# A change to a kernel

A Trainium2 kernel in raw Bass. Each change is traced through the code before it is run; then its result is given, and at the end why.

## The inputs

From the reference program:

~~~python
D_MODEL = 1024
BATCH = 1
SEQ = 256
DEPTH = 1
DEC_BATCH = 8
DEC_SEQ = 4
PAST_LEN = 2048
PAGE_SIZE = 128
D_MIX = D_MODEL
W_RWKV = D_MIX // 2
N_R = 64
H_R = W_RWKV // N_R
LORA_W = D_MODEL // 16
LORA_A = D_MODEL // 16
LORA_G = D_MODEL // 8
R_PROJ = 3 * W_RWKV + LORA_W + LORA_A + LORA_G
GN_EPS = 64e-5
W_GDN = D_MIX - W_RWKV
D_G = 128
H_G = W_GDN // D_G
GDN_CONV_DIM = 3 * W_GDN
CONV_W = 4
G_PROJ = GDN_CONV_DIM + W_GDN + 2 * H_G
P_TOT = R_PROJ + G_PROJ
GDN_CHUNK = 64
N_MEM = 256
H_X = 4
D_X = D_MODEL // H_X
N_EXPERTS = 32
TOP_K = 4
D_FF = D_MODEL
SWIGLU_LIMIT = 7.0
SWIGLU_ALPHA = 1.702
MOE_BLOCK = 128
RMS_EPS = 1e-6
kernel_name = 'hymba_rwkv7_gdn_memx_moe_step'
F32 = jnp.float32
~~~

The reference program's inputs, by name, type and shape:

~~~text
x_prompt: float32 [1, 256, 1024]
x_sample: float32 [8, 4, 1024]
mem_prompt: float32 [1, 256, 1024]
state_rwkv: float32 [1, 8, 8, 64, 64]
state_rwkv_shift: float32 [1, 8, 1792]
state_gdn: float32 [1, 8, 4, 128, 128]
state_gdn_conv: float32 [1, 8, 3, 1536]
cache_mem_k: float32 [1, 8, 256, 4, 256]
cache_mem_v: float32 [1, 8, 256, 4, 256]
norm_mix: float32 [1, 1024]
w_in: float32 [1, 1024, 3848]
mu_shift: float32 [1, 1792]
w0: float32 [1, 512]
w2_decay: float32 [1, 64, 512]
a0: float32 [1, 512]
a2_iclr: float32 [1, 64, 512]
g2_gate: float32 [1, 128, 512]
k_k: float32 [1, 512]
k_a: float32 [1, 512]
r_k: float32 [1, 8, 64]
lnx_w: float32 [1, 512]
lnx_b: float32 [1, 512]
conv_w: float32 [1, 4, 1536]
a_log: float32 [1, 4]
dt_bias: float32 [1, 4]
gdn_norm_w: float32 [1, 128]
w_out: float32 [1, 1024, 1024]
norm_cross: float32 [1, 1024]
norm_mem: float32 [1, 1024]
wq_x: float32 [1, 1024, 1024]
wk_x: float32 [1, 1024, 1024]
wv_x: float32 [1, 1024, 1024]
wo_x: float32 [1, 1024, 1024]
norm_ffn: float32 [1, 1024]
router_w: float32 [1, 1024, 32]
router_b: float32 [1, 32]
w1_e: float32 [1, 32, 1024, 2048]
b1_e: float32 [1, 32, 2048]
w2_e: float32 [1, 32, 1024, 1024]
b2_e: float32 [1, 32, 1024]
final_norm: float32 [1024]
~~~

## The kernel

This version passes the check below. Parts that the changes do not touch are left out, as marked.

~~~python
import math
from contextlib import ExitStack
import concourse.bass as bass
from concourse import mybir
F32 = mybir.dt.float32
I32 = mybir.dt.int32
ALU = mybir.AluOpType
ACT = mybir.ActivationFunctionType
AXX = mybir.AxisListType.X
P = 128
D = 1024
KC = D // P
TP, NB, TS = 256, 8, 4
NS = NB * TS
T = TP + NS
TILES = [(0, P), (P, P), (TP, NS)]
HR, NR = 8, 64
HG, DG = 4, 128
# ... lines 19 to 28 left out
RW = 1 + TP + NB * (1 + TS)
GW = CW - 1 + TP + NB * (CW - 1 + TS)
NM = 256
HX, DX = 4, 256
# ... lines 33 to 39 left out
class Count:
    def __init__(self, sem):
        self.sem, self.n = sem, 0
    def inc(self, ins):
        self.n += 1
        ins.then_inc(self.sem, 1)
        return self.n
    def step(self, eng, ins):
        self.inc(ins)
        eng.wait_ge(self.sem, self.n)
# ... lines 50 to 55 left out
def semaphores(nc, st, prefix):
    made = []
    def make(name):
        made.append(nc.alloc_semaphore(f"{prefix}_{name}"))
# ... lines 60 to 66 left out
        def sb(st, name, shape, dt=F32, side="left"):
            return st.enter_context(nc.sbuf_tensor(name, shape, dt, side=side))
        ps = outer.enter_context(nc.psum_tensor("ps", [P, 8, 512], F32))
        ident = sb(outer, "ident", [P, P])
# ... lines 71 to 83 left out
    def __init__(self, nc, a, outer, sb):
        self.nc, self.a, self.outer, self.sb = nc, a, outer, sb
    def start(self):
        sem = semaphores(self.nc, self.outer, "ah")
# ... lines 88 to 121 left out
    st = ExitStack()
# ... lines 123 to 153 left out
    m.be = sb(st, "be", [P, NCR * PAIRS, CR])
# ... lines 155 to 166 left out
    keep = semaphores(nc, st, "mx")
# ... lines 168 to 171 left out
    m.stage_in, m.sst_in = (semaphores(nc, states, "st")(n) for n in ("stage_in", "sst_in"))
# ... lines 173 to 187 left out
S_BE, S_G, S_GC, S_NEG, S_EG, S_KT, S_GL, S_X, S_Y, S_U, S_DT, S_AL = range(12)
# ... lines 189 to 191 left out
    def __init__(self, kind, i, group, at, n):
        self.kind, self.i, self.group, self.at, self.n = kind, i, group, at, n
# ... lines 194 to 212 left out
        sem = semaphores(nc, st, "in")
        lvl, tri, tr64, tr4, stri, head64, blk4, bm4 = m.lvl, m.tri, m.tr64, m.tr4, m.stri, m.head64, m.blk4, m.bm4
        vec, sc, xm = m.vec, m.sc, m.xm
        hT = m.yT
# ... lines 217 to 250 left out
        pr = sb(st, "pr", [P, 4, RW])
# ... lines 252 to 279 left out
        a_done, a_t, sq_ready, ss_done, root, sg_t = (sem(n) for n in ("a", "a_t", "sq", "ss", "root", "sg_t"))
# ... lines 281 to 285 left out
        th_v, sq, sqd, gss, groot, inv_ok, spread, n_ok, zth = (
            sem(n) for n in ("th_v", "gsq", "sqd", "gss", "groot", "inv_ok", "spread", "n_ok", "zth"))
# ... lines 288 to 960 left out
def over(ap, n, at=1):
    v = ap.unsqueeze(at)
    shape = list(v.shape)
    shape[at] = n
    return v.broadcast_to(shape)
class Inversion:
    def __init__(self, nc, ps, ident, m, sem, flats, own, mb, gmx, tinv, tinvg):
        NGR, U, LV = 3, 8, 6
# ... lines 969 to 974 left out
        t_ok = [sem(f"t_ok{g}") for g in range(NGR)]
        x_done, x_ok = [sem(f"x_done{g}") for g in range(NGR)], [sem(f"x_ok{g}") for g in range(NGR)]
        z_done, z_ok = [sem(f"z_done{g}") for g in range(NGR)], [sem(f"z_ok{g}") for g in range(NGR)]
        n_done, n_ok, p_done, p_ok, q_done = (sem(n) for n in ("n_done", "n_ok", "p_done", "p_ok", "q_done"))
# ... lines 979 to 1081 left out
    def __init__(self, nc, a, a_out, w, sem, ident, ps, hTm, kT, vtm):
        self.nc, self.ident, self.ps, self.hTm, self.kT, self.vtm = nc, ident, ps, hTm, kT, vtm
        self.w = w
        self.w_in = [sem(f"kv_in{j}") for j in range(self.NW)]
        self.summed, self.kept = sem("kv_sum"), sem("kv_kept")
        self.stored = [sem(f"kv_out{j}") for j in range(2)]
        self.k_out = a_out[6][0, 0].rearrange("(i p) h d -> p i h d", p=P)
        self.v_out = a_out[7][0, 0].rearrange("(i p) h d -> p i (h d)", p=P)
        self.src = [a[n][0].rearrange("(p c) n -> p c n", c=KC) for n in ("wk_x", "wv_x")]
        self.stages = [q for j in range(HX) for q in (("k", j), ("turn", j))] + [("v", j) for j in range(HX)]
        self.other = {("turn", 0): 3, ("turn", 1): 1, ("v", 1): 5}
# ... lines 1093 to 1108 left out
        before = [s for s in self.stages[:self.at(kind, j)] if self.bank(s) == self.bank((kind, j))]
# ... lines 1110 to 1146 left out
    sem = semaphores(nc, st, "sa")
# ... lines 1148 to 1175 left out
    made, masked, in_ok, ct_ok, t_done, t_ok, x_done, x_ok, z_done, z_ok = (
        sem(n) for n in ("made", "masked", "si", "ct", "t", "t_ok", "x", "x_ok", "z", "z_ok"))
    kept, picked, back = sem("kept"), sem("picked"), sem("back")
    r_ok, r0_ok, zg_ok, vm_ok, small, ug_ok, un_ok, ym, um_ok, ugm_ok = (
        sem(n) for n in ("r", "r0", "zg", "vm", "small", "ug", "un", "ym", "um", "ugm"))
# ... lines 1181 to 1486 left out
    def __init__(self, ap):
        self.ap, self.at = ap, 0
# ... lines 1489 to 1496 left out
def states_and_chunks(nc, a, out, sb, ps, ident, ones, m):
    with ExitStack() as st:
        sem = semaphores(nc, st, "pc")
# ... lines 1500 to 1581 left out
        def mask_products(dve):
            dve.wait_ge(s.back, PAIRS)
            for q in by_dve:
# ... lines 1585 to 1591 left out
                else:
                    u = PAIRS * q[1]
                    dst = mb if q[0] == "mb" else mk
                    nc.vector.tensor_tensor(dst[:, u:u + PAIRS], b.rearrange("p (u j t) -> p u j t", u=PAIRS, j=2),
                                            over(m.tr64h[:, :, :], PAIRS), ALU.mult).then_inc(v_done, 1)
# ... lines 1597 to 1599 left out
        def keep_turns(act):
            def turn(q):
                act.wait_ge(pe_done, order.index(q) + 1)
                b = ps[:, bank[q], :]
                for h in range(HG):
                    u = 4 * q[1] + h
                    if q[0] == "kt":
                        ins = nc.scalar.activation(kt[:, u, :], b[:, P * h:P * h + P], ACT.Copy,
                                                   scale=m.sc[:, S_KT, u:u + 1])
# ... lines 1609 to 1634 left out
        ks_done, w_done, o_done, s_done = (sem(n) for n in ("ks_done", "w_done", "o_done", "s_done"))
        r0_ok, qs_ok, ug_ok, o_ok, s_ok = (sem(n) for n in ("r0_ok", "qs_ok", "ug_ok", "o_ok", "s_ok"))
        last_done = sem("last_done")
        mch = Count(sem("mch"))
# ... lines 1639 to 1685 left out
        def new_rr(act, c):
            act.wait_ge(r_done, c + 1)
            nc.scalar.copy(flat(rr), ps[:, 0, 0:256]).then_inc(r_ok, 1)
        with nc.Block() as block:
            @block.sync
            def _(sp):
                s.stores(sp)
                store_states(sp)
                m.kv.load(sp, 6)
                sp.wait_ge(s_ok, 2)
                sp.dma_start(out[4][0, 0].rearrange("h k v -> k h v"), ss).then_inc(m.last_out, 16)
            @block.gpsimd
            def _(pool):
                s.fills(pool)
                clear(pool)
                pool.wait_ge(s.mm, 2)
                pool.wait_ge(s.picked, 3)
                rows.spread(pool)
                inv.begin_cuts(pool, [(v_done, 1 + by_dve.index(("mb", 2 * g + 1))) for g in range(2)],
                               (rows.row_done, 2))
# ... lines 1706 to 1751 left out
            def _(act):
                s.copies(act)
                keep_turns(act)
                inv.copies(act)
                new_rr(act, 0)
                inv.copy_p(act)
                for c in range(NCR):
                    if c:
                        new_rr(act, c)
                    if c == 2:
                        act.wait_ge(ks_done, 2)
                        for h in range(HG):
                            ins = nc.scalar.activation(qs[:, h, :], ps[:, 5, P * h:P * h + P], ACT.Copy,
                                                       scale=m.sc[:, S_EG, 4 + h:5 + h])
                        ins.then_inc(qs_ok, 1)
                    if c == 1:
                        act.wait_ge(o_done, 1)
                        nc.scalar.copy(flat(m.y_g[:, 0:4, :]), ps[:, 7, :]).then_inc(o_ok, 1)
                    act.wait_ge(y_done, c + 1)
                    nc.scalar.copy(flat(m.y_r[:, PAIRS * c:PAIRS * c + PAIRS, :]), ps[:, 2, 0:256]).then_inc(y_ok, 1)
                act.wait_ge(last_done, 1)
                nc.scalar.copy(flat(m.last_r), ps[:, 5, 0:256])
            @block.vector
            def _(dve):
# ... lines 1776 to 1780 left out
                for c in range(NCR):
# ... lines 1782 to 1799 left out
                    nc.vector.tensor_tensor(new, new, over(m.plast[:, :, c], NR, 2),
# ... lines 1801 to 1803 left out
                    if c % 2:
                        dve.wait_ge(s_done, i + 1)
                        if i == 0:
                            nc.vector.tensor_copy(flat(ss), ps[:, 4, :]).then_inc(s_ok, 1)
                        else:
# ... lines 1809 to 1812 left out
                            dve.wait_ge(o_done, 2)
                            dve.wait_ge(qs_ok, 1)
                            nc.vector.tensor_tensor(flat(m.y_g[:, 4:8, :]), ps[:, 7, :], flat(qs), ALU.add)
def read_out(nc, out, sb, ps, ident, eps, m, ahead):
    with ExitStack() as st:
        sem = semaphores(nc, st, "ro")
# ... lines 1819 to 1822 left out
        zeroed, v_ok, root, spread, turned, kept = (sem(n) for n in ("zeroed", "var", "root", "spread", "turned", "kept"))
        d = Count(sem("dve"))
# ... lines 1825 to 1827 left out
        with nc.Block() as block:
            @block.sync
            def _(sp):
                sp.dma_start(out[2][0, 0].rearrange("(q h) v k -> (h v) q k", h=2), m.last_r).then_inc(m.last_out, 16)
                ahead.half(sp, ahead.wa, "w_out", ahead.out_in, 0)
                m.kv.load(sp, 7)
                ahead.half(sp, ahead.wa, "w_out", ahead.out_in, 1)
                sp.wait_ge(m.last_out, 32)
                sp.wait_ge(m.state_out, 16 * 8 * PAIRS)
                sp.wait_ge(m.rowc_out, 32)
                for s in m.kv.stored:
                    sp.wait_ge(s, 16 * HX // 2)
            @block.gpsimd
            def _(pool):
                nc.gpsimd.memset(ye[:, :, :], 0.0).then_inc(zeroed, 1)
                zero_dead(nc, st)
            @block.scalar
            def _(act):
                act.wait_ge(v_ok, 1)
                nc.scalar.activation(mom[:, 2, :], mom[:, 1, :], ACT.Sqrt, bias=eps[:, 1:2], scale=1.0 / NR).then_inc(
                    root, 1)
                m.kv.take(act, "v", 1)
                act.wait_ge(v_ok, 2)
                nc.scalar.activation(mom[:, 3, 0:9], mom[:, 3, 0:9], ACT.Sqrt, bias=eps[:, 0:1],
                                     scale=1.0 / DG).then_inc(root, 1)
                m.kv.take(act, "v", 2)
            @block.vector
            def _(dve):
                d.step(dve, nc.vector.tensor_reduce(mom[:, 0, :], y[:, :, :], AXX, ALU.add))
                d.step(dve, nc.vector.tensor_scalar(mom[:, 0, :], mom[:, 0, :], 1.0 / NR, None, ALU.mult))
                d.step(dve, nc.vector.tensor_tensor(y[:, :, :], y[:, :, :], over(mom[:, 0, :], NR, 2), ALU.subtract))
                d.step(dve, nc.vector.tensor_tensor(sqr, y[:, :, :], y[:, :, :], ALU.mult))
                nc.vector.tensor_reduce(mom[:, 1, :], sqr, AXX, ALU.add).then_inc(v_ok, 1)
                dve.wait_ge(v_ok, 1)
                d.step(dve, nc.vector.tensor_tensor(sqg, g[:, :, :], g[:, :, :], ALU.mult))
                nc.vector.tensor_reduce(mom[:, 3, 0:9], sqg, AXX, ALU.add).then_inc(v_ok, 1)
                dve.wait_ge(root, 1)
                d.step(dve, nc.vector.reciprocal(mom[:, 2, :], mom[:, 2, :]))
                dve.wait_ge(zeroed, 1)
                nc.vector.tensor_tensor(y[:, 0:16, :], y[:, 0:16, :], over(mom[:, 2, 0:16], NR, 2), ALU.mult).then_inc(
                    spread, 1)
                for q in range(4):
                    r, h = slice(NS * q, NS * q + NS), q % 2
                    ins = nc.vector.tensor_tensor(ye[r, :, 64 * h:64 * h + 64], y[r, 16:18, :],
                                                  over(mom[r, 2, 16:18], NR, 2), ALU.mult)
                ins.then_inc(spread, 1)
                dve.wait_ge(root, 2)
                d.step(dve, nc.vector.reciprocal(mom[:, 3, 0:9], mom[:, 3, 0:9]))
                nc.vector.tensor_tensor(g[:, :, :], g[:, :, :], over(mom[:, 3, 0:9], DG, 2), ALU.mult).then_inc(gok, 1)
# ... lines 1877 to 1884 left out
                for p in range(PAIRS):
                    for h in range(2):
                        r = slice(64 * h, 64 * h + 64)
                        c0 = P * (p // 2) + 64 * (p % 2) + NS * h
                        ins = scaled(r, p, slice(TP, T), ps[r, 4, c0:c0 + NS])
# ... lines 1890 to 1900 left out
            @block.tensor
            def _(pe):
                m.kv.product(pe, "v", 1)
                m.kv.first_half(pe, "v", 2)
                pe.wait_ge(spread, 1)
                for p in range(PAIRS):
                    for c in range(NCR):
                        for h in range(2):
                            r = slice(64 * h, 64 * h + 64)
                            ins = nc.tensor.matmul(ps[r, p, CR * c:CR * c + CR], y[r, PAIRS * c + p, :], ident[r, r],
                                                   start=True, stop=True)
                    ins.then_inc(turned, 1)
                m.kv.second_half(pe, "v", 2)
                pe.wait_ge(spread, 2)
                for p2 in range(2):
                    nc.tensor.transpose(ps[:, 4, P * p2:P * p2 + P], ye[:, p2, :], ident[:])
                pe.wait_ge(gok, 1)
                pe.wait_ge(m.kv.kept, m.kv.at("v", 1) + 1)
                nc.tensor.transpose(ps[:, 4, 2 * P:3 * P], g[:, 8, :], ident[:]).then_inc(turned, 1)
                for i in range(2):
                    for h in range(HG):
                        ins = nc.tensor.transpose(ps[:, 5 + 2 * i, P * h:P * h + P], g[:, 4 * i + h, :], ident[:])
                    ins.then_inc(turned, 1)
                m.kv.first_half(pe, "v", 3)
                m.kv.part(pe, "v", 3, 1).then_inc(m.v_last, 1)
def attention(nc, a, out, ahead, sb, ps, ident, ones, x, g8, stat, eps, m):
    with ExitStack() as st:
        sem = semaphores(nc, st, "at")
        oT = ahead.oT = sb(ahead.outer, "oT", [P, KC, T])
        with ExitStack() as s0:
            yT = hT = m.yT
            kT, vtm = m.kv.kT, m.kv.vtm
            wout, wq = ahead.wa, ahead.wb
            part = sb(s0, "out_p", [P, DX])
            qT = sb(s0, "qT", [P, KC, T])
            rstd = sb(s0, "x_rstd", [P, 3])
            rep4 = sb(s0, "x_rep4", [NS, 4, NS])
            junk = oT[:, :, :].rearrange("p c t -> p (c t)")
            qm = sb(s0, "qm", [P, NB, 2, 4, NS])
# ... lines 1940 to 1945 stand in the diff
                by_dve = KC // 2
                summed = sem("q_sum")
                out_done, part_ok, added, qm_zero, q_kept = (sem(n) for n in ("out_done", "part_ok", "added", "qm_zero", "q_kept"))
                tiles = [(i, half) for i in range(2) for half in range(2)]
                def turned_at(i, c):
# ... lines 1951 to 1961 stand in the diff
                        sp.wait_ge(m.v_kept, 1)
                        m.kv.store_v(sp, m.v_out)
                        for b in range(NB):
# ... lines 1965 to 1970 stand in the diff
                        def prompt(k):
                            i, half = tiles[k]
                            pe.wait_ge(ahead.out_in[half], 16)
                            for c in range(KC):
                                ins = nc.tensor.matmul(ps[:, k, :], yT[:, c, P * i:P * i + P],
# ... lines 1976 to 1984 left out
                        for c in range(KC):
                            for j in range(4):
                                ins = nc.tensor.matmul(ps[NS * j:NS * j + NS, 4, 0:DX], yT[:, c, TP:T],
                                                       wout[:, c, DX * j:DX * j + DX], start=(c == 0), stop=(c == KC - 1),
                                                       tile_position=(0, NS * j))
# ... lines 1990 to 1993 left out
                        for j in range(4):
                            ins = nc.tensor.matmul(ps[:NS, 5 + j // 2, DX * (j % 2):DX * (j % 2) + DX],
# ... lines 1996 to 2006 left out
                        for n in range(KC):
# ... lines 2008 to 2014 left out
                            for c in range(KC):
                                if n == 0:
                                    pe.wait_ge(kept0, c + 1)
                                    if c == 0:
                                        pe.wait_ge(kept_s, 1)
                                        pe.wait_ge(kept1[0], 1)
                                    if c >= by_dve:
                                        pe.wait_ge(kept1[1], c - by_dve + 1)
# ... lines 2023 to 2028 stand in the diff
                            n = TILES[i][1]
                            nc.scalar.activation(junk[:n, D * (k % 2):D * (k % 2) + D], x[:n, i, :], ACT.Square,
                                                 accum_out=stat[:n, i, 0:1]).then_inc(sq_ok, 1)
                        def keep(i, c, done):
                            t0, n = TILES[i]
                            act.wait_ge(turned[i], 4 * (c // 4) + 4)
                            nc.scalar.activation(hT[:, c, t0:t0 + n], turned_at(i, c), ACT.Copy,
                                                 scale=g8[:, 1, c:c + 1]).then_inc(done, 1)
                        act.wait_ge(m.v_last, 1)
                        nc.scalar.copy(vtm[:, :, DX * 3:], ps[:, 6, :].rearrange("p (i n) -> p i n", i=2)).then_inc(
                            m.v_kept, 1)
                        act.wait_ge(out_done, 3)
                        nc.scalar.copy(part[:, :], ps[:, 4, 0:DX]).then_inc(part_ok, 1)
# ... lines 2042 to 2051 left out
                        act.wait_ge(rep_done, 1)
                        nc.scalar.activation(rstd[:, 2:3], ps[:, 7, 0:1], ACT.Sqrt, bias=eps[:, 0:1],
                                             scale=1.0 / D).then_inc(root_ok, 1)
                        act.wait_ge(sq_ok, 3)
                        nc.scalar.activation(rstd[:, 0:2], stat[:, 0:2, 0], ACT.Sqrt, bias=eps[:, 0:1],
                                             scale=1.0 / D).then_inc(root_ok, 1)
# ... lines 2058 to 2063 stand in the diff
                            ins = nc.vector.tensor_copy(
                                rep4[:, c, :].rearrange("p (r h t) -> p r h t", h=HX, t=TS),
                                over(ident[:NS, :NS].rearrange("p (r c t) -> p r c t", r=2, c=4)[:, :, c, :], HX, 2))
                        ins.then_inc(rep_ok, 1)
                        def add(k):
                            i, half = tiles[k]
                            v = x[:, i, 512 * half:512 * half + 512]
                            nc.vector.tensor_tensor(v, v, ps[:, k, :], ALU.add).then_inc(added, 1)
                        def keep(i, cs, done):
# ... lines 2073 to 2075 left out
                            nc.vector.tensor_tensor(hT[:, 0:cs, t0:t0 + n], src.rearrange("p (c t) -> p c t", c=cs),
                                                    over(g8[:, 1, 0:cs], n, 2), ALU.mult).then_inc(done, 1)
# ... lines 2078 to 2081 left out
                        cache.turn_k(dve, 0)
# ... lines 2083 to 2087 left out
                        cache.turn_k(dve, 1)
                        dve.wait_ge(out_done, 6)
                        add(3)
                        keep(2, KC, kept_s)
                        keep(1, by_dve, kept1[0])
# ... lines 2093 to 2099 stand in the diff
                            for k in range(4):
                                for r in range(2):
                                    to = qm[NS * g:NS * g + NS, 4 * r:4 * r + 4, :, k, 16 * r:16 * r + 16].rearrange(
                                        "p c e (h t) -> p c e h t", t=TS)
                                    src = qT[NS * k:NS * k + NS, g::4, TP + 16 * r:TP + 16 * r + 16].rearrange(
                                        "p e (c t) -> p c e t", t=TS)
# ... lines 2106 to 2115 stand in the diff
        mx = sb(st, "pa_mx", [P, 3, 8])
        pm = hT[:, :, :].rearrange("p c t -> p (c t)")[:, 0:2 * NB * P].rearrange("p (m b t) -> p m b t", m=2, b=NB)
        spr = sb(st, "s_probs", [P, NM])
        os_ = sb(st, "s_o", [P, NM])
        smx = sb(st, "sx_mx", [P, 3])
        s_done, mx_ok, e_ok, n_ok, p_turned, t_ok, o_done, d = (
            sem(n) for n in ("scores", "max", "exp", "norm", "p_turned", "t_ok", "o_done", "chain"))
        zeroed, ss_done, smx_ok, se_ok, sp_ok, pt_done, pm_ok, so_done, so_ok, ot_done = (
            sem(n) for n in ("zeroed", "ss_done", "smx_ok", "se_ok", "sp_ok", "pt_done", "pm_ok", "so_done", "so_ok",
# ... lines 2125 to 2270 stand in the diff
    def __init__(self, nc, a, sb, st, wb):
        sem = semaphores(nc, st, "ca")
        self.nc = nc
        own = sb(st, "kvc", [P, 9, 2 * D])
        self.slots = [own[:, j] for j in range(9)] + [wb[:, 2 * j:2 * j + 2, :].rearrange("p i n -> p (i n)")
                                                      for j in range(4)]
        self.first_in, self.late_in = ([sem(f"{n}_in{j}") for j in range(4)] for n in ("first", "late"))
        self.k_turned, self.q_ok = sem("k_turned"), sem("q_ok")
        self.kd = a["cache_mem_k"][0].rearrange("b (m q) (e f) (j u) -> b f j m (q e) u", m=NS, f=2, j=2)
        self.vd = a["cache_mem_v"][0].rearrange("b (i p) h d -> b p i (h d)", p=P)
    def load_k(self, sp, b):
        raw = self.slots[RAW_AT[b]].rearrange("p (q u) -> p q u", u=P)
        if b >= 4:
            sp.wait_ge(self.k_turned, b - 3)
# ... lines 2285 to 2287 left out
    def turn_k(self, dve, b):
        dve.wait_ge(self.first_in[b % 4], 16 * 4 * (b // 4 + 1))
        if b >= 5:
            dve.wait_ge(self.k_turned, b)
        self.nc.vector.transpose(self.slots[TURNED_AT[b]], self.slots[RAW_AT[b]]).then_inc(self.k_turned, 1)
    def k_at(self, b):
        return self.slots[TURNED_AT[b]].rearrange("p (q e k m) -> p e k q m", q=NB, e=2, k=4)
    def load_v(self, sp, b):
        sp.dma_start(self.v_at(b)[0], self.vd[b]).then_inc(self.v_at(b)[1][0], 16)
    def v_at(self, b):
        landed = (self.first_in[b], 16 * 4 * 2 + 16) if b < 4 else (self.late_in[b - 4], 16)
        return self.slots[V_AT[b]].rearrange("p (i n) -> p i n", i=2), landed
CAP = 64
HK = 4
# ... lines 2302 to 2309 left out
def experts(nc, a, out, ahead, sb, ps, ident, ones, x, g8, stat, eps):
    with ExitStack() as st:
        sem = semaphores(nc, st, "mo")
# ... lines 2313 to 2317 left out
        oT = ahead.oT
        early, later = (t[:, :, :].rearrange("p c t -> p (c t)") for t in (ahead.yT, oT))
        h_tm = early[:, 0:2 * D].rearrange("p (i d) -> p i d", i=2)
        part = early[:, 2 * D:2 * D + DX]
# ... lines 2322 to 2354 left out
        gf, gf4, fy4 = w1[1][0][:, 0, 0:D], w1[1][0][:, 1, 0:DX], w1[1][0][:, 1, DX:2 * DX]
        fy = [h_tm[:, 0, :], h_tm[:, 1, :], fy4]
        gf_in, normed, stored, squared, rooted = (sem(n) for n in ("gf_in", "normed", "stored", "squared", "rooted"))
        inverted, ended, grouped, last_in = (sem(n) for n in ("inverted", "ended", "grouped", "last_in"))
# ... lines 2359 to 2362 left out
        last_bank = (6, 3, 0)
# ... lines 2364 to 2400 left out
        def gather_samples(c, b):
            for j in range(4):
                r, m = slice(NS * j, NS * j + NS), CAP * (j % 2)
                ins = nc.tensor.matmul(ps[m:m + CAP, b + j // 2, 0:4 * CAP], hs[r, c, :],
                                       sel[r, 2].rearrange("p e t -> p (e t)"), start=False, stop=True,
                                       tile_position=(NS * j, m))
# ... lines 2407 to 2411 left out
        def take_x(dst, c, b):
            nc.vector.tensor_tensor(dst, ps[:, b:b + 2, 0:4 * CAP].rearrange("p h (e t) -> p h e t", e=4),
                                    over(over(gfx[:, :, c], 4, 2), CAP, 3), ALU.mult).then_inc(xT_ok, 1)
        def select(tiles=range(3), done=None):
            for i in tiles:
                ins = nc.vector.tensor_tensor(sel[:, i], over(iota[:, :], 4), over(offs[:, i, :], CAP, 2),
                                              ALU.is_equal)
            ins.then_inc(sel_ok if done is None else done, 1)
        def weigh(e):
            for i in range(3):
                ins = nc.vector.tensor_scalar(gsel[:, i], over(iota[:, :], 2), off[:, i:i + 1],
# ... lines 2423 to 2426 left out
        with ExitStack() as rt:
            sem = semaphores(nc, rt, "rt")
            hT = big[:, 0:KC * T].rearrange("p (c t) -> p c t", c=KC)
# ... lines 2430 to 2445 left out
            rstd = sb(rt, "rstd", [P, 3])
# ... lines 2447 to 2451 left out
            summed, part_ok, added = sem("summed"), sem("part_ok"), sem("added")
# ... lines 2453 to 2456 left out
            shifted, ex, masked, counted, over_ok, ranked, hit_ok, listed = (
                sem(n) for n in ("shift", "exp", "mask", "count", "over", "rank", "hit", "list"))
            m_ok, gated, g_turned, spread, b2_in, tab_ok, bias_ok, xs_in = (
                sem(n) for n in ("m_ok", "gated", "g_turned", "spread", "b2_in", "tab_ok", "bias_ok", "xs_in"))
            pool_c, d = Count(sem("pool")), Count(sem("dve"))
# ... lines 2462 to 2469 left out
            with nc.Block() as block:
                @block.sync
                def _(sp):
                    ahead.first_experts(sp)
                    sp.wait_ge(summed, 6)
# ... lines 2475 to 2552 left out
                    for j in range(4):
                        sp.dma_start(gf4[NS * j:NS * j + NS, :], fn[DX * j:DX * j + DX].partition_broadcast(NS)).then_inc(
                            gf_in, 16)
                    for at, i in enumerate(ends[:2]):
# ... lines 2557 to 2559 left out
                        else:
                            dst = out[1].rearrange("b t d -> (b t) d")
                            for j in range(4):
                                sp.dma_start(dst[:, DX * j:DX * j + DX], fy4[NS * j:NS * j + NS, :]).then_inc(stored, 16)
                    sp.wait_ge(stored, 16 * 6)
                @block.gpsimd
                def _(pool):
                    def step(ins):
                        pool_c.step(pool, ins)
                    step(nc.gpsimd.memset(stri, 1.0))
                    step(nc.gpsimd.affine_select(stri, stri, [[1, P]], ALU.is_ge, 0.0, -1, -1))
                    step(nc.gpsimd.memset(stri4, 1.0))
                    step(nc.gpsimd.affine_select(stri4, stri4, [[0, 4], [1, NS]], ALU.is_ge, 0.0, -1, -1))
                    step(nc.gpsimd.iota(iota[:, :], [[1, CAP]], 0, 0, allow_small_or_imprecise_dtypes=True))
                    step(nc.gpsimd.iota(lists[:, 0, :], [[-NE, 4]], 0, 1, allow_small_or_imprecise_dtypes=True))
                    nc.gpsimd.memset(base[:, 0:NE], 1.0).then_inc(placed, 1)
                    pool.wait_ge(summed, 6)
                    nc.gpsimd.memset(y[:, :], 0.0).then_inc(y_ok, 1)
                    nc.gpsimd.memset(gT[:, :, :], 0.0).then_inc(cleared, 1)
                    zero_dead(nc, st)
                @block.tensor
                def _(pe):
# ... lines 2582 to 2610 left out
                    def turn_logits():
                        pe.wait_ge(lgT_ok, 1)
                        for j, r in enumerate(quarter):
                            ins = nc.tensor.matmul(ps[r, 6, 2 * NE:3 * NE], lgT, ident[:NE, :NE], start=True, stop=True,
                                                   tile_position=(0, NS * j))
# ... lines 2616 to 2623 left out
                    def route():
                        project(0).then_inc(summed, 1)
                        project(1).then_inc(summed, 1)
# ... lines 2627 to 2631 left out
                        ins.then_inc(summed, 1)
                        project(2).then_inc(summed, 1)
# ... lines 2634 to 2637 left out
                        ins.then_inc(summed, 1)
# ... lines 2639 to 2660 left out
                        project(3, range(6, KC)).then_inc(summed, 1)
# ... lines 2662 to 2919 left out
                    def power(k):
                        act.wait_ge(hg_ok, k + 1)
                        nc.scalar.activation(th[:, :], hg[:, :], ACT.Tanh, scale=ALPHA / 2).then_inc(th_ok, 1)
# ... lines 2923 to 3197 left out
    arrays, ins, outs = {}, {}, []
# ... lines 3199 to 3201 left out
        ins[name] = nc.dram_tensor(f"in_{name}_dram", arr.shape, _mybir.dt.from_np(arr.dtype),
                                   kind="ExternalInput").ap()
# ... lines 3204 to 3208 left out
~~~

## The check

Each version is built for the chip and then run in the instruction-level simulator with its race detector on. The run must end, and the outputs must be finite and agree with the reference within bounds. A version can fail by a data race, a semaphore race, a deadlock, NaN or inf, wrong values, a read of memory that it has not written, or a refusal by the build. The simulator fills memory that was never written with NaN and refuses most reads of bytes that still belong to an earlier tile.

## Change 1, to the kernel above

~~~diff
--- before.py
+++ after.py
@@ -1940,6 +1940,7 @@
             cache = Cache(nc, a, sb, s0, ahead.wb)
             with ExitStack() as s1:
                 sem = semaphores(nc, s1, "q")
+                inverted = Count(sem("inverted"))
                 turned, sq_ok, rep_ok, rep_done, root_ok = (
                     [sem(f"turned{i}") for i in range(3)], sem("sq"), sem("rep_ok"), sem("rep"), sem("root"))
                 kept0, kept_s, kept1 = sem("kept0"), sem("kept_s"), [sem("kept1_v"), sem("kept1_a")]
@@ -1951,11 +1952,13 @@
                     t0, n = TILES[i]
                     b, at = (7, NS * c) if i == 2 else (2 * i + c // 4, P * (c % 4))
                     return ps[:, b, at:at + n]
+                attend = Attend(nc, sb, s1, ps, ident, qT, kT, vtm, oT, rstd, hT, qm, cache, summed, q_kept)
                 with nc.Block() as block:
                     @block.gpsimd
                     def _(pool):
                         nc.gpsimd.memset(qm[:, :, :, :, :], 0.0).then_inc(qm_zero, 1)
                         zero_dead(nc, st)
+                        attend.gpsimd(pool)
                     @block.sync
                     def _(sp):
                         ahead.whole(sp, wq, "wq_x", ahead.wq_in)
@@ -1965,6 +1968,7 @@
                             cache.load_k(sp, b)
                         sp.wait_ge(out_done, 6)
                         ahead.halves(sp, ahead.wa, "wo_x", ahead.wo_in)
+                        attend.sync(sp)
                         sp.wait_ge(m.v_out, 16)
                     @block.tensor
                     def _(pe):
@@ -2023,6 +2027,7 @@
                                 ins = nc.tensor.matmul(ps[:, n, 0:T], wq[:, c, P * n:P * n + P], hT[:, c, :],
                                                        start=(c == 0), stop=(c == KC - 1))
                             ins.then_inc(summed, 1)
+                        attend.tensor(pe)
                     @block.scalar
                     def _(act):
                         def square(k, i):
@@ -2058,6 +2063,7 @@
                         for n in range(KC):
                             act.wait_ge(summed, n + 1)
                             nc.scalar.mul(qT[:, n, :], ps[:, n, 0:T], DX ** -0.5).then_inc(q_kept, 1)
+                        attend.scalar(act)
                     @block.vector
                     def _(dve):
                         for c in range(4):
@@ -2093,7 +2099,7 @@
                         for b in range(2, NB):
                             cache.turn_k(dve, b)
                         dve.wait_ge(root_ok, 2)
-                        nc.vector.reciprocal(rstd[:, :], rstd[:, :])
+                        inverted.step(dve, nc.vector.reciprocal(rstd[:, :], rstd[:, :]))
                         dve.wait_ge(qm_zero, 1)
                         for g in range(4):
                             dve.wait_ge(q_kept, 5 + g)
@@ -2106,10 +2112,10 @@
                                     for e in range(2):
                                         ins = nc.vector.tensor_copy(to[:, :, e, 2 * e + g // 2, :], src[:, :, e, :])
                             ins.then_inc(cache.q_ok, 1)
-            attend(nc, sb, ps, ident, qT, kT, vtm, oT, rstd, hT, qm, cache)
+                        attend.vector(dve)
         ahead.experts()
-def attend(nc, sb, ps, ident, qT, kT, v, oT, rstd, hT, qm, cache):
-    with ExitStack() as st:
+class Attend:
+    def __init__(self, nc, sb, st, ps, ident, qT, kT, v, oT, rstd, hT, qm, cache, q_sum, q_kept):
         sem = semaphores(nc, st, "ax")
         pr = cache.slots[PROBS_AT].rearrange("p (u m) -> p u m", u=8)
         pT = cache.slots[PROBS_T_AT].rearrange("p (h m t) -> p h m t", h=HX, m=2)
@@ -2125,146 +2131,144 @@
                              "ot_done"))
         ch = Count(d)
         out_bank, last_bank = (4, 5, 6), (0, 1)
-        with nc.Block() as block:
-            @block.gpsimd
-            def _(pool):
-                nc.gpsimd.memset(pm[:, :, :, :], 0.0).then_inc(zeroed, 1)
-            @block.sync
-            def _(sp):
-                for b in range(NB):
-                    if b >= 3:
-                        sp.wait_ge(ss_done, 1 if b < 7 else 2)
-                    cache.load_v(sp, b)
-            @block.tensor
-            def _(pe):
-                def prompt_scores(h):
+        def gpsimd(pool):
+            pool.wait_ge(q_sum, KC)
+            nc.gpsimd.memset(pm[:, :, :, :], 0.0).then_inc(zeroed, 1)
+        def sync(sp):
+            sp.wait_ge(q_sum, KC)
+            for b in range(NB):
+                if b >= 3:
+                    sp.wait_ge(ss_done, 1 if b < 7 else 2)
+                cache.load_v(sp, b)
+        def tensor(pe):
+            def prompt_scores(h):
+                pe.wait_ge(q_kept, 2 * h + 2)
+                for i in range(2):
+                    for dc in range(2):
+                        ins = nc.tensor.matmul(ps[:, h, NM * i:NM * i + NM], qT[:, 2 * h + dc, P * i:P * i + P],
+                                               kT[:, 2 * h + dc, :], start=(dc == 0), stop=(dc == 1))
+                ins.then_inc(s_done, 1)
+            def scores(r):
+                pe.wait_ge(cache.k_turned, 4 * r + 4)
+                pe.wait_ge(cache.q_ok, 4)
+                for e in range(2):
+                    for k in range(4):
+                        for c in range(4):
+                            b, q = 4 * r + c, slice(NS * c, NS * c + NS)
+                            ins = nc.tensor.matmul(ps[q, 7, 0:NM], qm[:, b, e, k, :], cache.k_at(b)[:, e, k],
+                                                   start=(r == 0 and e == 0 and k == 0),
+                                                   stop=(r == 1 and e == 1 and k == 3), tile_position=(0, NS * c))
+                ins.then_inc(ss_done, 1)
+            prompt_scores(0)
+            prompt_scores(1)
+            scores(0)
+            prompt_scores(2)
+            prompt_scores(3)
+            scores(1)
+            for h in range(HX):
+                pe.wait_ge(n_ok, h + 1)
+                for mt in range(2):
                     for i in range(2):
-                        for dc in range(2):
-                            ins = nc.tensor.matmul(ps[:, h, NM * i:NM * i + NM], qT[:, 2 * h + dc, P * i:P * i + P],
-                                                   kT[:, 2 * h + dc, :], start=(dc == 0), stop=(dc == 1))
-                    ins.then_inc(s_done, 1)
-                def scores(r):
-                    pe.wait_ge(cache.k_turned, 4 * r + 4)
-                    pe.wait_ge(cache.q_ok, 4)
-                    for e in range(2):
-                        for k in range(4):
-                            for c in range(4):
-                                b, q = 4 * r + c, slice(NS * c, NS * c + NS)
-                                ins = nc.tensor.matmul(ps[q, 7, 0:NM], qm[:, b, e, k, :], cache.k_at(b)[:, e, k],
-                                                       start=(r == 0 and e == 0 and k == 0),
-                                                       stop=(r == 1 and e == 1 and k == 3), tile_position=(0, NS * c))
-                    ins.then_inc(ss_done, 1)
-                prompt_scores(0)
-                prompt_scores(1)
-                scores(0)
-                prompt_scores(2)
-                prompt_scores(3)
-                scores(1)
-                for h in range(HX):
-                    pe.wait_ge(n_ok, h + 1)
+                        ins = nc.tensor.transpose(ps[:, h, NM * mt + P * i:NM * mt + P * i + P],
+                                                  pr[:, 2 * h + i, P * mt:P * mt + P], ident[:])
+                ins.then_inc(p_turned, 1)
+            def prompt_out(h, dcs=range(2)):
+                pe.wait_ge(t_ok, h + 1)
+                for dc in dcs:
                     for mt in range(2):
-                        for i in range(2):
-                            ins = nc.tensor.transpose(ps[:, h, NM * mt + P * i:NM * mt + P * i + P],
-                                                      pr[:, 2 * h + i, P * mt:P * mt + P], ident[:])
-                    ins.then_inc(p_turned, 1)
-                def prompt_out(h, dcs=range(2)):
-                    pe.wait_ge(t_ok, h + 1)
-                    for dc in dcs:
-                        for mt in range(2):
-                            c0 = DX * h + P * dc
-                            b = last_bank[dc] if h == HX - 1 else out_bank[h]
-                            ins = nc.tensor.matmul(ps[:, b, TP * dc:TP * dc + TP], v[:, mt, c0:c0 + P],
-                                                   pT[:, h, mt, :], start=(mt == 0), stop=(mt == 1))
-                    return ins
-                prompt_out(0).then_inc(o_done, 1)
-                prompt_out(1).then_inc(o_done, 1)
-                pe.wait_ge(t_ok, HX)
-                pe.wait_ge(sp_ok, 1)
+                        c0 = DX * h + P * dc
+                        b = last_bank[dc] if h == HX - 1 else out_bank[h]
+                        ins = nc.tensor.matmul(ps[:, b, TP * dc:TP * dc + TP], v[:, mt, c0:c0 + P],
+                                               pT[:, h, mt, :], start=(mt == 0), stop=(mt == 1))
+                return ins
+            prompt_out(0).then_inc(o_done, 1)
+            prompt_out(1).then_inc(o_done, 1)
+            pe.wait_ge(t_ok, HX)
+            pe.wait_ge(sp_ok, 1)
+            for mt in range(2):
+                ins = nc.tensor.transpose(ps[:, 1, P * mt:P * mt + P], spr[:, P * mt:P * mt + P], ident[:])
+            ins.then_inc(pt_done, 1)
+            prompt_out(2).then_inc(o_done, 1)
+            pe.wait_ge(pm_ok, 1)
+            for b in range(NB):
+                vb, w = cache.v_at(b)
+                pe.wait_ge(*w)
                 for mt in range(2):
-                    ins = nc.tensor.transpose(ps[:, 1, P * mt:P * mt + P], spr[:, P * mt:P * mt + P], ident[:])
-                ins.then_inc(pt_done, 1)
-                prompt_out(2).then_inc(o_done, 1)
-                pe.wait_ge(pm_ok, 1)
-                for b in range(NB):
-                    vb, w = cache.v_at(b)
-                    pe.wait_ge(*w)
-                    for mt in range(2):
-                        for h in range(HX):
-                            r = slice(NS * h, NS * h + NS)
-                            ins = nc.tensor.matmul(ps[r, 2, 0:DX], pm[:, mt, b, r], vb[:, mt, DX * h:DX * h + DX],
-                                                   start=(b == 0 and mt == 0), stop=(b == NB - 1 and mt == 1),
-                                                   tile_position=(0, NS * h))
-                ins.then_inc(so_done, 1)
-                prompt_out(3, range(1)).then_inc(o_done, 1)
-                pe.wait_ge(so_ok, 1)
-                for dc in range(2):
-                    ins = nc.tensor.transpose(ps[:, 3, P * dc:P * dc + P], os_[:, P * dc:P * dc + P], ident[:])
-                ins.then_inc(ot_done, 1)
-                prompt_out(3, range(1, 2)).then_inc(o_done, 1)
-            @block.vector
-            def _(dve):
-                def largest(h):
-                    dve.wait_ge(s_done, h + 1)
-                    ch.step(dve, nc.vector.tensor_reduce(mx[:, 0, 2 * h:2 * h + 2],
-                                                         ps[:, h, :].rearrange("p (i m) -> p i m", i=2), AXX, ALU.max,
-                                                         negate=True))
-                    nc.vector.tensor_tensor(mx[:, 0, 2 * h:2 * h + 2], mx[:, 0, 2 * h:2 * h + 2], rstd[:, 0:2],
-                                            ALU.mult).then_inc(mx_ok, 1)
-                def divide(h):
-                    dve.wait_ge(e_ok, 2 * h + 2)
-                    ch.step(dve, nc.vector.reciprocal(mx[:, 2, 2 * h:2 * h + 2], mx[:, 1, 2 * h:2 * h + 2]))
-                    nc.vector.tensor_tensor(pr[:, 2 * h:2 * h + 2, :], pr[:, 2 * h:2 * h + 2, :],
-                                            over(mx[:, 2, 2 * h:2 * h + 2], NM, 2), ALU.mult).then_inc(n_ok, 1)
-                largest(0)
-                largest(1)
-                divide(0)
-                largest(2)
-                divide(1)
-                largest(3)
-                divide(2)
-                dve.wait_ge(ss_done, 2)
-                ch.step(dve, nc.vector.tensor_reduce(smx[:, 0:1], ps[:, 7, 0:NM], AXX, ALU.max, negate=True))
-                nc.vector.tensor_tensor(smx[:, 0:1], smx[:, 0:1], rstd[:, 2:3], ALU.mult).then_inc(smx_ok, 1)
-                divide(3)
-                for h in range(HX):
-                    dve.wait_ge(p_turned, h + 1)
-                    nc.vector.tensor_copy(pT[:, h].rearrange("p m t -> p (m t)"), ps[:, h, :]).then_inc(t_ok, 1)
-                dve.wait_ge(se_ok, 1)
-                ch.step(dve, nc.vector.reciprocal(smx[:, 2:3], smx[:, 1:2]))
-                nc.vector.tensor_scalar(spr[:, :], spr[:, :], smx[:, 2:3], None, ALU.mult).then_inc(sp_ok, 1)
-                dve.wait_ge(zeroed, 1)
-                dve.wait_ge(pt_done, 1)
-                for b in range(NB):
-                    ins = nc.vector.tensor_copy(
-                        pm[:, :, b, :].rearrange("p m (h t) -> p m h t", h=HX)[:, :, :, TS * b:TS * b + TS],
-                        ps[:, 1, 0:256].rearrange("p (m c r h t) -> p m c r h t", m=2, c=4, r=2, h=HX)[:, :, b % 4, b // 4])
-                ins.then_inc(pm_ok, 1)
-                dve.wait_ge(ot_done, 1)
-                for dc in range(2):
-                    nc.vector.tensor_copy(oT[:, dc::2, TP:], ps[:, 3, P * dc:P * dc + P].rearrange(
-                        "p (h t) -> p h t", h=HX))
-            @block.scalar
-            def _(act):
-                def power(h):
-                    act.wait_ge(mx_ok, h + 1)
-                    for u in (2 * h, 2 * h + 1):
-                        nc.scalar.activation(pr[:, u, :], ps[:, h, NM * (u % 2):NM * (u % 2) + NM], ACT.Exp,
-                                             bias=mx[:, 0, u:u + 1], scale=rstd[:, u % 2:u % 2 + 1],
-                                             accum_out=mx[:, 1, u:u + 1]).then_inc(e_ok, 1)
-                for h in range(HX):
-                    power(h)
-                act.wait_ge(smx_ok, 1)
-                nc.scalar.activation(spr[:, :].rearrange("p (m q) -> p q m", q=NB),
-                                     ps[:, 7, 0:NM].rearrange("p (q m) -> p q m", q=NB), ACT.Exp, bias=smx[:, 0:1],
-                                     scale=rstd[:, 2:3], accum_out=smx[:, 1:2]).then_inc(se_ok, 1)
-                for h in range(HX - 1):
-                    act.wait_ge(o_done, h + 1)
-                    nc.scalar.copy(oT[:, 2 * h:2 * h + 2, 0:TP], ps[:, out_bank[h], :].rearrange("p (c t) -> p c t", c=2))
-                act.wait_ge(so_done, 1)
-                nc.scalar.copy(os_[:, :], ps[:, 2, 0:DX]).then_inc(so_ok, 1)
-                for dc in range(2):
-                    act.wait_ge(o_done, HX + dc)
-                    nc.scalar.copy(oT[:, 2 * HX - 2 + dc, 0:TP], ps[:, last_bank[dc], TP * dc:TP * dc + TP])
+                    for h in range(HX):
+                        r = slice(NS * h, NS * h + NS)
+                        ins = nc.tensor.matmul(ps[r, 2, 0:DX], pm[:, mt, b, r], vb[:, mt, DX * h:DX * h + DX],
+                                               start=(b == 0 and mt == 0), stop=(b == NB - 1 and mt == 1),
+                                               tile_position=(0, NS * h))
+            ins.then_inc(so_done, 1)
+            prompt_out(3, range(1)).then_inc(o_done, 1)
+            pe.wait_ge(so_ok, 1)
+            for dc in range(2):
+                ins = nc.tensor.transpose(ps[:, 3, P * dc:P * dc + P], os_[:, P * dc:P * dc + P], ident[:])
+            ins.then_inc(ot_done, 1)
+            prompt_out(3, range(1, 2)).then_inc(o_done, 1)
+        def vector(dve):
+            def largest(h):
+                dve.wait_ge(s_done, h + 1)
+                ch.step(dve, nc.vector.tensor_reduce(mx[:, 0, 2 * h:2 * h + 2],
+                                                     ps[:, h, :].rearrange("p (i m) -> p i m", i=2), AXX, ALU.max,
+                                                     negate=True))
+                nc.vector.tensor_tensor(mx[:, 0, 2 * h:2 * h + 2], mx[:, 0, 2 * h:2 * h + 2], rstd[:, 0:2],
+                                        ALU.mult).then_inc(mx_ok, 1)
+            def divide(h):
+                dve.wait_ge(e_ok, 2 * h + 2)
+                ch.step(dve, nc.vector.reciprocal(mx[:, 2, 2 * h:2 * h + 2], mx[:, 1, 2 * h:2 * h + 2]))
+                nc.vector.tensor_tensor(pr[:, 2 * h:2 * h + 2, :], pr[:, 2 * h:2 * h + 2, :],
+                                        over(mx[:, 2, 2 * h:2 * h + 2], NM, 2), ALU.mult).then_inc(n_ok, 1)
+            largest(0)
+            largest(1)
+            divide(0)
+            largest(2)
+            divide(1)
+            largest(3)
+            divide(2)
+            dve.wait_ge(ss_done, 2)
+            ch.step(dve, nc.vector.tensor_reduce(smx[:, 0:1], ps[:, 7, 0:NM], AXX, ALU.max, negate=True))
+            nc.vector.tensor_tensor(smx[:, 0:1], smx[:, 0:1], rstd[:, 2:3], ALU.mult).then_inc(smx_ok, 1)
+            divide(3)
+            for h in range(HX):
+                dve.wait_ge(p_turned, h + 1)
+                nc.vector.tensor_copy(pT[:, h].rearrange("p m t -> p (m t)"), ps[:, h, :]).then_inc(t_ok, 1)
+            dve.wait_ge(se_ok, 1)
+            ch.step(dve, nc.vector.reciprocal(smx[:, 2:3], smx[:, 1:2]))
+            nc.vector.tensor_scalar(spr[:, :], spr[:, :], smx[:, 2:3], None, ALU.mult).then_inc(sp_ok, 1)
+            dve.wait_ge(zeroed, 1)
+            dve.wait_ge(pt_done, 1)
+            for b in range(NB):
+                ins = nc.vector.tensor_copy(
+                    pm[:, :, b, :].rearrange("p m (h t) -> p m h t", h=HX)[:, :, :, TS * b:TS * b + TS],
+                    ps[:, 1, 0:256].rearrange("p (m c r h t) -> p m c r h t", m=2, c=4, r=2, h=HX)[:, :, b % 4, b // 4])
+            ins.then_inc(pm_ok, 1)
+            dve.wait_ge(ot_done, 1)
+            for dc in range(2):
+                nc.vector.tensor_copy(oT[:, dc::2, TP:], ps[:, 3, P * dc:P * dc + P].rearrange(
+                    "p (h t) -> p h t", h=HX))
+        def scalar(act):
+            def power(h):
+                act.wait_ge(mx_ok, h + 1)
+                for u in (2 * h, 2 * h + 1):
+                    nc.scalar.activation(pr[:, u, :], ps[:, h, NM * (u % 2):NM * (u % 2) + NM], ACT.Exp,
+                                         bias=mx[:, 0, u:u + 1], scale=rstd[:, u % 2:u % 2 + 1],
+                                         accum_out=mx[:, 1, u:u + 1]).then_inc(e_ok, 1)
+            for h in range(HX):
+                power(h)
+            act.wait_ge(smx_ok, 1)
+            nc.scalar.activation(spr[:, :].rearrange("p (m q) -> p q m", q=NB),
+                                 ps[:, 7, 0:NM].rearrange("p (q m) -> p q m", q=NB), ACT.Exp, bias=smx[:, 0:1],
+                                 scale=rstd[:, 2:3], accum_out=smx[:, 1:2]).then_inc(se_ok, 1)
+            for h in range(HX - 1):
+                act.wait_ge(o_done, h + 1)
+                nc.scalar.copy(oT[:, 2 * h:2 * h + 2, 0:TP], ps[:, out_bank[h], :].rearrange("p (c t) -> p c t", c=2))
+            act.wait_ge(so_done, 1)
+            nc.scalar.copy(os_[:, :], ps[:, 2, 0:DX]).then_inc(so_ok, 1)
+            for dc in range(2):
+                act.wait_ge(o_done, HX + dc)
+                nc.scalar.copy(oT[:, 2 * HX - 2 + dc, 0:TP], ps[:, last_bank[dc], TP * dc:TP * dc + TP])
+        self.gpsimd, self.sync, self.tensor, self.vector, self.scalar = gpsimd, sync, tensor, vector, scalar
 RAW_AT, TURNED_AT, V_AT = (8, 7, 6, 5, 8, 7, 6, 5), (0, 1, 2, 3, 4, 8, 7, 6), (9, 10, 11, 0, 1, 2, 3, 4)
 PROBS_AT, PROBS_T_AT = 5, 12
 class Cache:
~~~

### Trace

1. The hunks in order.
 - 1940: adds `inverted`, a Count on a new semaphore.
 - 1951: builds `Attend(...)` in `s1`, before the Block. This allocates `mx`, `spr`, `os_`, `smx` and the "ax" semaphores.
 - gpsimd, sync, tensor, scalar: each queue gains its attention part behind its projection part.
 - 2093: the reciprocal of `rstd` goes through `inverted.step`.
 - 2106: vector gains its part, and the separate call is gone.
 - 2125: the old block becomes five closures. The new waits are `pool.wait_ge(q_sum, KC)`, `sp.wait_ge(q_sum, KC)` and `pe.wait_ge(q_kept, 2 * h + 2)`.
 - What disappears is the end of one Block and the start of the next between projection and attention, so every order that boundary gave must now come from elsewhere, here from semaphores.

2. PSUM on the tensor queue. Projection n writes `ps[:, n, 0:T]`, and scalar reads it before raising `q_kept` to n+1. `prompt_scores(0)` writes bank 0 after `q_kept` 2, and the reader of bank 0 finished at 1. h=1 writes bank 1 after 4, h=3 writes bank 3 after 8. The `qT` chunks read are 2h and 2h+1, kept by exactly 2h+2. The count fits both bank and operand.

3. `scores(0)` writes bank 7, whose last reader is scalar's copy for n=7. Does anything order them? `cache.q_ok` 4 comes from g=3 on vector, which waits `q_kept` 5+3=8. Group g reads chunks g and g+4, so 5+g is the right count. `qm` zeroing is ordered by `qm_zero`. Banks 4, 5 and 6 for `prompt_out` come later still on the same tensor queue. No conflict here.

4. `pm` aliases `hT`: 2*8*128 = 2048 of 8*288 = 2304 elements. Its memset must follow the last projection matmul that reads `hT`. Gpsimd waits `q_sum` 8, and `ins.then_inc(summed, 1)` sits on the last matmul of each n. The writers of `hT` (`keep`) precede those matmuls through `kept0`, `kept_s` and `kept1`. Ordered.

5. `rstd`. The reciprocal is waited on by vector itself through `inverted.step`, so `largest`'s `rstd[:, 0:2]` reads finished data. Scalar's `scale=rstd[...]` follows `mx_ok`, which comes after that. The VectorE warning in the Trainium skill, that its drain does not protect a same-engine read-after-write, is answered by this step.

6. Slots. `PROBS_AT` 5 is the raw slot of b=3 and b=7. `turn_k(7)` reads it on vector, and scalar writes `pr` only after `mx_ok` 1, from a later vector instruction on a strict FIFO queue. `PROBS_T_AT` 12 is `wb[:, 6:8]`, part of `wq`; vector writes `pT` after `p_turned`, behind all projections on tensor. `junk` aliases `oT`; scalar waits `sq_ok` 3, raised by its own writes of `junk`, before its `oT` copies, and vector's write follows `ot_done`. These all hold.

7. V loads, memory side. b=0,1,2 go to slots 9, 10, 11, chunks 0 to 5 of `wq`, after `q_sum` 8, so the matmuls have finished reading. b=3..6 go to slots 0..3, turned keys of batches 0..3, after `ss_done` 1. b=7 goes to slot 4 after `ss_done` 2, when batch 4's scores are read. The bytes are safe.

8. V loads, semaphore side. `v_at` says that for b<4 the load increments `self.first_in[b]`, and tensor waits for 16*4*2+16 = 144. The same `first_in[b]` counts the K loads of b and b+4, 64 each. Vector's `turn_k` waits `self.first_in[b % 4], 16 * 4 * (b // 4 + 1)`: 64 for b=0, 128 for b=4. Must `turn_k(4)`'s wait be over before `load_v(0)` adds its 16? Before the change the Block boundary put all of vector's `turn_k` calls ahead of any V load.

9. Orders available now for `load_v(0)` on sync. Its queue ran `load_k(0..7)`. `load_k(b)` for b>=4 waits `k_turned` b-3, so the strongest is `load_k(7)` with `k_turned` 4, meaning turns 0 to 3. Then come `out_done` 6, `ahead.halves` (its body is left out), and `q_sum` 8. Does `q_sum` 8 imply turn 4? Tensor's projections wait `kept0`, `kept_s` and `kept1`. On vector, `keep(2, KC, kept_s)` and `keep(1, by_dve, kept1[0])` stand before `for b in range(2, NB): cache.turn_k(dve, b)`. So `q_sum` implies nothing about turns 2 to 7.

10. The trip by hand.
 - `first_in[0]` is 64 after `load_k(0)`. `load_k(4)` was issued after `k_turned` 1, and its engine completions may still be outstanding.
 - Vector waits for 128 in `turn_k(4)`. Sync, past `k_turned` 4 and `q_sum` 8, issues `load_v(0)`.
 - If `load_k(4)` stands at 112 and `load_v(0)` adds 16, the wait at 128 passes with a K piece not landed in slot 8.
 - Could both being on the sync queue order them? The Trainium skill's DMA page says completion is not FIFO per issuing engine, and that two DMAs in flight sharing one semaphore can let a wait pass early. Queue order does not close it.
 - The same holds for `load_v(1)` against `turn_k(5)` on `first_in[1]`, and `load_v(2)` against `turn_k(6)` on `first_in[2]`.

11. `load_v(3)`: it waits `ss_done` 1, and `scores(0)` waits `cache.q_ok` 4, raised on vector after `turn_k(7)` in program order. So `first_in[3]` is past its wait. b=4..7 use `late_in`, not shared with K. Only the first three loads are exposed.

12. Deadlock check. Tensor's `scores(0)` needs `q_ok` 4 and `k_turned` 4; vector reaches both without anything from attention on tensor, given `q_kept` 8, and scalar supplies that from `summed` 8. Sync's V waits come after all K loads are issued. No cycle.

13. Space and names. Attention's tensors coexist with `s1`, whose printed part holds semaphores, and `s0` was open before too. The total number of live semaphores cannot be formed from the printed lines. `Attend`, `PROBS_AT` and `over` exist at module level when called; the operands of the moved instructions are unchanged.

14. Weighing. PSUM, `hT`, `wq`, `rstd` and slot reuse are closed by the waits, new and old. What remains is the unordered increment on `first_in[0..2]`: vector's waits at 128 in `turn_k(4..6)` can be met partly by V loads. It is structural rather than a matter of timing, provided the detector orders increments by waits and not by queue position. Wrong bytes in slots 8, 7 and 6 would be a consequence, met after the semaphore fault. The forecast is a semaphore race; the doubt is whether same-queue transfers are taken as ordered.

Verdict before the run: it fails with a semaphore race (chance of passing: 22 in 100).

### Result

The version failed with a semaphore race.

~~~text
SemaphoreRace: SP (I-3887) increments semaphore 161:ca_first_in0 from 128 to 144 and is not ordered after DVE (I-4408)'s wait for it >= 128, which can be met by SP (I-3864) (incremented it to 80), SP (I-3865) (incremented it to 96), SP (I-3866) (incremented it to 112), SP (I-3867) (incremented it to 128) and also by SP (I-3865) (incremented it to 96), SP (I-3866) (incremented it to 112), SP (I-3867) (incremented it to 128) and this update: on hardware the wait may pass after either.
~~~

## Trying a fix

Steps 8 to 10 found this: `load_v(0)`, I-3887, raises `ca_first_in0` from 128 to 144 unordered with I-4408, the wait for 128 in `turn_k(4)`. Each of `load_v(0)` to `load_v(2)` must follow `turn_k(b + 4)`, whose increment brings `k_turned` to b + 5.

~~~diff
--- before.py
+++ after.py
@@ -2138,5 +2138,7 @@
             sp.wait_ge(q_sum, KC)
             for b in range(NB):
-                if b >= 3:
+                if b < 3:
+                    sp.wait_ge(cache.k_turned, b + 5)
+                else:
                     sp.wait_ge(ss_done, 1 if b < 7 else 2)
                 cache.load_v(sp, b)
~~~

Sync now waits for `k_turned` 5, 6 and 7 before the three exposed loads, so vector has passed its wait for 128 on the same semaphore each time. Vector reaches those turns without any V load, since all K loads are issued earlier on sync, so no cycle arises. The remaining doubt is a second fault that the race hid, most likely an order over reused slots that the old Block boundary gave. A pass is expected. Chance of passing: 82 in 100.

The patched version passed the check.

The run shows that ordering the first three V loads after turns 4 to 6 is enough. The "must" written before the run is too strict: a V load is also safe once it is ordered after the K increments that the wait for 128 counts. The doubt about a second fault did not come true in the check, and the patched version was not run on a chip. The patch cures the fault. It gives up the overlap of each `load_v(b)` of the three with the turns up to `turn_k(b + 4)`. V semaphores of their own for b<4, made beside `self.late_in` and named in `v_at`, would keep it, if the semaphore total leaves room for them; that was not run.

## Why change 1 failed

The deciding rule stands in the Trainium skill's DMA page: with two DMAs in flight on one semaphore, a wait can pass before the earlier one has fully landed, and stale data was seen on trn2. A chip can therefore be harmed: `turn_k(4)` could transpose unlanded bytes in slot 8. Before the change `attend` had its own Block, which put every `turn_k` ahead of the V loads.

The trace in hindsight. Steps 8 to 10 decided it, and they hold.

Step 11's limit to three loads holds: `scores(0)` waits `cache.q_ok` 4, raised after `turn_k(7)`, and b from 4 on uses `late_in`. The patched version adds a wait for those three loads alone and passes.

The result settles the doubt in step 14: queue position on SP is not taken as ordering the completions. Step 8's "64 each" rested on the left-out body of `load_k`, inferred from the wait; the four increments in the message bear it out for the load of batch 4. Step 9 left `ahead.halves` unread, and step 13 left the semaphore total open; the patched version shows no refusal.

To carry over. When a DMA semaphore is shared by an earlier and a later set of transfers, and an order between them is removed, as by merging two Blocks, check each later increment against every wait on the earlier count. It must be ordered after that wait, or after all the increments that the wait counts. A wait that protects the bytes, such as `q_sum` here, need not protect the semaphore.
